# A change to a kernel

A Trainium2 kernel in Tile for eight cores. Each change is traced through the code before it is run; then its result is given, and at the end why.

## The inputs

From the reference program:

~~~python
D_MODEL = 2048
BATCH = 1
SEQ = 256
DEPTH = 1
D_PLE = 256
D_MIX = D_MODEL
POOL_WIDTH = D_MIX // 2
POOL_GROUPS = 4
POOL_GC = POOL_WIDTH // POOL_GROUPS
POOL_WINDOWS = (2, 4, 8, 16)
ATTN_HEADS = 8
HEAD_DIM = 128
ATTN_WIDTH = ATTN_HEADS * HEAD_DIM
IDX_HEADS = 16
IDX_DIM = 64
TOPK_MAX = 256
N_BUCKETS = 32
MAX_DISTANCE = 128
D_FF = 5632
CONV_WIDTH = 3
Q_BLOCK = 128
EPS = 1e-6
IN_SIZES = (POOL_WIDTH, ATTN_WIDTH, ATTN_WIDTH, ATTN_WIDTH,
            IDX_HEADS * IDX_DIM, IDX_DIM, IDX_HEADS)
D_IN = sum(IN_SIZES)
kernel_name = "hymba_pool_dsa_convffn_ple"
_drawn_inputs = setup_float32
def setup_float32(seed: int = 0) -> dict:
    key = jax.random.key(0)
    ks = jax.random.split(key, 20)
    f32 = jnp.float32
    nrm = lambda k, shape, scale: jax.random.normal(k, shape, f32) * scale
    return {
        "x": nrm(ks[0], (BATCH, SEQ, D_MODEL), 1.0),
        "p": nrm(ks[1], (DEPTH, BATCH, SEQ, D_PLE), 1.0),
        "g_mix": 1.0 + nrm(ks[2], (DEPTH, D_MODEL), 0.02),
        "w_in": nrm(ks[3], (DEPTH, D_MODEL, D_IN), D_MODEL ** -0.5),
        "w_pool": nrm(ks[4], (DEPTH, POOL_GROUPS, POOL_GC, POOL_GC), POOL_GC ** -0.5),
        "pool_scale": 1.0 + nrm(ks[5], (DEPTH, POOL_WIDTH), 0.02),
        "rel_bias": nrm(ks[6], (N_BUCKETS, ATTN_HEADS), 0.5),
        "w_out": nrm(ks[7], (DEPTH, D_MIX, D_MODEL), D_MIX ** -0.5),
        "g_ffn": 1.0 + nrm(ks[8], (DEPTH, D_MODEL), 0.02),
        "w_up": nrm(ks[9], (DEPTH, D_MODEL, 2 * D_FF), D_MODEL ** -0.5),
        "conv_w": 1.0 / CONV_WIDTH + nrm(ks[10], (DEPTH, CONV_WIDTH, 2 * D_FF), 0.2),
        "conv_b": nrm(ks[11], (DEPTH, 2 * D_FF), 0.01),
        "w_down": nrm(ks[12], (DEPTH, D_FF, D_MODEL), D_FF ** -0.5),
        "g_ple": 1.0 + nrm(ks[13], (DEPTH, D_MODEL), 0.02),
        "w_ple_gate": nrm(ks[14], (DEPTH, D_MODEL, D_MODEL), D_MODEL ** -0.5),
        "w_ple_proj": nrm(ks[15], (DEPTH, D_PLE, D_MODEL), D_PLE ** -0.5),
        "g_final": 1.0 + nrm(ks[16], (D_MODEL,), 0.02),
    }
def setup_float32(seed=0):
    import zlib
    import numpy as np
    out = dict(_drawn_inputs(seed))
    spreads = {}
    factors = {'g_mix': 2.865,
     'pool_scale': 5.534,
     'g_ffn': 8.0,
     'conv_b': 22.703,
     'g_ple': 64.0,
     'g_final': 8.433}
    for name, (base, spread) in spreads.items():
        noise = np.random.default_rng([zlib.crc32(name.encode()), seed]).standard_normal(out[name].shape)
        drawn = base * np.exp(spread * noise) if base else spread * noise
        out[name] = __import__('jax').numpy.asarray(drawn.astype(out[name].dtype))
    for name, factor in factors.items():
        out[name] = (out[name] * factor).astype(out[name].dtype)
    return out
def setup_inputs():
    return {k: jnp.asarray(v).astype(jnp.bfloat16) for k, v in setup_float32(0).items()}
~~~

## The kernel

This version passes the check below.

~~~python
import math
import numpy as np
import concourse.bass as bass
from concourse import mybir
BF = mybir.dt.bfloat16
FH = mybir.dt.float16
F32 = mybir.dt.float32
AF = mybir.ActivationFunctionType
ALU = mybir.AluOpType
AX = mybir.AxisListType
C = ("core_a", "core_b", "hbm")
G = [list(range(8))]
NEG = -1e30
SENT = -3e38
EPS = 1e-6
def input_shard_spec():
    return {
        "w_pool": (None, ("core_a", "core_b"), None, "hbm"),
        "pool_scale": (None, C),
        "rel_bias": (None, C),
        "w_out": (None, None, C),
        "g_ffn": (None, C),
        "w_down": (None, None, C),
        "g_ple": (None, C),
        "w_ple_gate": (None, None, C),
        "w_ple_proj": (None, None, C),
        "g_final": (C,),
    }
def _t5_bucket(n):
    n = np.maximum(n, 0)
    nf = np.maximum(n, 1).astype(np.float32)
    large = 16 + (np.log(nf / np.float32(16)) / np.float32(math.log(8.0)) * np.float32(16)).astype(np.int32)
    large = np.minimum(large, 31)
    return np.where(n < 16, n, large)
def _bf(a):
    import ml_dtypes
    return np.ascontiguousarray(a.astype(np.float32).astype(ml_dtypes.bfloat16))
def _consts():
    ident = np.eye(128)
    m = np.arange(128)
    e = (m[:, None] % 32 == np.arange(32)[None, :]).astype(np.float32)
    hs = np.zeros((128, 132))
    for h in range(16):
        hs[64 + h, 0:128] = m // 32 == h // 4
        hs[h, 128 + h % 4] = 1.0
    j = np.arange(512)
    dist = 255 - j
    onehot = np.zeros((128, 512))
    b = _t5_bucket(dist)
    for jj in range(511):
        if dist[jj] >= 0:
            onehot[b[jj], jj] = 1.0
        else:
            onehot[32, jj] = 1.0
    shared = np.concatenate([ident, e, onehot, hs], axis=1)
    cm = np.zeros((8, 32, 256))
    s = np.arange(256)
    for r in range(8):
        for a in range(2):
            for p in range(16):
                q = a * 128 + r * 16 + p
                cm[r, a * 16 + p] = np.where(s <= q, -s * 2.0 ** -100, -1e32)
    band = np.zeros((4, 256, 256))
    for g, w in enumerate((2, 4, 8, 16)):
        for t in range(256):
            lo = max(t + 1 - w, 0)
            band[g, lo:t + 1, t] = 1.0 / (t + 1 - lo)
            band[g, t, t] -= 1.0
    return _bf(shared), _bf(cm), _bf(band)
def kernel(tc, ins, outs):
    nc = tc.nc
    import contextlib
    with contextlib.ExitStack() as st:
        sb = st.enter_context(tc.sbuf_pool(name="sb", bufs=1))
        psA = st.enter_context(tc.psum_pool(name="psA", bufs=4))
        psB = st.enter_context(tc.psum_pool(name="psB", bufs=1))
        E = mybir.EngineType
        with tc.manual_schedule(engines={E.PE, E.Activation, E.DVE, E.SP}):
            _body(tc, nc, ins, outs, sb, psA, psB)
def _body(tc, nc, ins, outs, sb, psA, psB):
    c_sh, c_cm, c_band = _consts()
    d_sh = nc.inline_tensor(c_sh, name="c_sh")
    d_cm = nc.inline_tensor(c_cm, name="c_cm")
    d_band = nc.inline_tensor(c_band, name="c_band")
    def T(shape, dt, name, tag=None):
        return sb.tile(shape, dt, name=name, tag=tag or name)
    def mm(out, lhsT, rhs, start, stop):
        return nc.tensor.matmul(out, lhsT=lhsT, rhs=rhs, start=start, stop=stop)
    class Block:
        def __init__(self, stream, outs):
            self.ctx = tc.collective(replica_groups=G, shared_outs=outs, sems=len(outs), stream=stream)
            self.cc = self.ctx.__enter__()
            self.left = list(self.cc.sems)
        def __call__(self, dst, src, pat, kind="repeat", **sizes):
            r = self.left.pop(0)
            n = self.cc.remote_dma_broadcast_einops(dst, src, remote_sem=r, sizes=sizes or None, **{kind: pat})
            self.cc.wait_inc(r, n, acquire=[dst])
            if not self.left:
                self.ctx.__exit__(None, None, None)
            return self.cc.last_trigger
    chain = []
    def bulk(out, in_, depth=4, after=None):
        i = nc.sync.dma_start(out=out, in_=in_)
        deps = [chain[-depth]] if len(chain) >= depth else []
        for d in deps + ([after] if after is not None else []):
            tc.add_manual_dep(i.ins, d.ins.name, mybir.DependencyInfo(
                mybir.DependencyClass.Sync, mybir.DependencyReason.DATA), reason="pace")
        chain.append(i)
        return i
    def parts(t, src, n=2, after=None):
        s = 16 // n
        for i in range(n):
            bulk(t[:, s * i:s * i + s], src[:, s * i:s * i + s], after=after if i == 0 else None)
    xtok = T([128, 2, 2048], BF, "xtok", "big0")
    x2d = ins["x"][0].rearrange("(a p) c -> p a c", p=128)
    rows = T([16, 128], BF, "rows")
    rows2 = T([16, 128], BF, "rows2")
    csh = T([128, 804], BF, "csh")
    rel1 = T([32, 1], BF, "rel1")
    nc.scalar.dma_start(out=csh[:, 0:160], in_=d_sh[:, 0:160])
    nc.scalar.dma_start(out=rows[0:16], in_=ins["g_mix"][0].rearrange("(k p) -> k p", p=128))
    nc.scalar.dma_start(out=rel1[:], in_=ins["rel_bias"][:, :])
    for j in range(4):
        nc.sync.dma_start(out=xtok[:, :, 512 * j:512 * j + 512], in_=x2d[:, :, 512 * j:512 * j + 512])
    pid = nc.sync.partition_id()
    pid_a = nc.scalar.partition_id()
    ident = csh[:, 0:128]
    esel = csh[:, 128:160]
    onehot = csh[0:33, 160:672]
    blk = csh[64:80, 672:800].rearrange("h (j n) -> h j n", j=4)
    hsel = csh[0:16, 800:804]
    win = ins["w_in"][0].rearrange("(k p) c -> p k c", p=128)
    wqi = T([128, 8, 256], BF, "wqi", "h0")
    src = win[:, bass.ds((pid_a % 2) * 8, 8), bass.ds((pid_a // 2) * 256 + 4096, 256)]
    for i in range(2):
        nc.scalar.dma_start(out=wqi[:, 4 * i:4 * i + 4], in_=src[:, 4 * i:4 * i + 4])
    nc.sync.dma_start(out=csh[0:80, 160:804], in_=d_sh[0:80, 160:804])
    wki = T([128, 16, 80], BF, "wki", "wki")
    for i in range(2):
        bulk(wki[:, 8 * i:8 * i + 8], win[:, 8 * i:8 * i + 8, 5120:5200])
    cm = T([32, 256], BF, "cm")
    nc.sync.dma_start(out=cm[:], in_=d_cm[bass.ds(pid, 1)].rearrange("r p s -> (r p) s"))
    wrm = T([128, 256], BF, "wrm", "frow")
    nc.vector.memset(wrm[:], 1.0)
    nc.gpsimd.memset(rows2[:], 0.0)
    ones_f = T([128, 128], F32, "ones_f")
    nc.vector.memset(ones_f[:], 1.0)
    junk = T([128, 2], F32, "junk")
    nc.scalar.copy(junk[:], ones_f[:, 0:2])
    ones_b = T([128, 1], BF, "ones_b")
    nc.vector.memset(ones_b[:], 1.0)
    mhalf = T([128, 2], F32, "mhalf")
    nc.vector.memset(mhalf[:], -0.5)
    relf = T([33, 128], BF, "relf")
    nc.vector.memset(relf[32:33], NEG)
    uts = [T([128, 258], F32, f"u{i}") for i in range(4)]
    for i in range(4):
        nc.gpsimd.memset(uts[i][:, 0:2], 0.0)
    swap = T([64, 64], F32, "swap")
    for h in range(2):
        nc.gpsimd.tensor_copy(swap[:, 32 * h:32 * h + 32], ident[0:64, 32 - 32 * h:64 - 32 * h])
    pid_g = nc.gpsimd.partition_id()
    nc.gpsimd.dma_start(out=rows2[0:2], in_=ins["g_ffn"][0].rearrange("(k p) -> k p", p=128))
    nc.gpsimd.dma_start(out=rows2[2:4], in_=ins["g_ple"][0].rearrange("(k p) -> k p", p=128))
    nc.gpsimd.dma_start(out=rows2[4:5], in_=ins["pool_scale"][:, :])
    crow = T([4, 2, 704], BF, "crow")
    for gv in range(2):
        nc.gpsimd.dma_start(out=crow[0:3, gv], in_=ins["conv_w"][0][:, bass.ds(pid_g * 704 + gv * 5632, 704)])
        nc.gpsimd.dma_start(out=crow[3:4, gv], in_=ins["conv_b"][:, bass.ds(pid_g * 704 + gv * 5632, 704)])
    ps_wrm = psB.tile([128, 256], F32, name="ps_wrm", tag="small")
    def warm(n):
        for _ in range(n):
            mm(ps_wrm[:], wrm[:, 0:128], wrm[:], True, True)
    warm(12)
    wrm2 = T([128, 1], F32, "wrm2")
    gps = psB.tile([128, 16], BF, name="gps", tag="lg")
    gcol = T([128, 16], F32, "gcol")
    gcol2 = T([128, 16], F32, "gcol2")
    gffn = lambda b: gcol2[:, b:1 + b]
    gple = lambda b: gcol2[:, 2 + b:3 + b]
    pscale = gcol2[:, 4:5]
    def rstd_from(ss_ap, name):
        ms = T([128, 2], F32, name + "_ms")
        nc.vector.tensor_scalar(out=ms[:], in0=ss_ap, scalar1=1.0 / 2048, scalar2=EPS, op0=ALU.mult, op1=ALU.add)
        r = T([128, 2], F32, name)
        nc.gpsimd.tensor_tensor(out=r[:], in0=ms[:], in1=mhalf[:], op=ALU.pow)
        return r
    def diag(r, name, act=False):
        dg = T([128, 2, 128], F32, name + "_dg")
        for a in range(2):
            if act:
                nc.scalar.activation(dg[:, a], ident, AF.Copy, scale=r[:, a:a + 1])
            else:
                nc.vector.tensor_scalar(out=dg[:, a], in0=ident, scalar1=r[:, a:a + 1], scalar2=None, op0=ALU.mult)
        return dg
    def bcast_row(dg, name):
        ps = psB.tile([128, 256], F32, name=name + "_ps", tag="small")
        mm(ps[:], ones_f[:], dg[:].rearrange("p a t -> p (a t)"), True, True)
        o = T([128, 256], F32, name)
        nc.vector.tensor_copy(o[:], ps[:])
        return o
    hT = T([128, 16, 256], FH, "hT", "big1")
    sqj = T([128, 4, 1024], BF, "sqj", "big2")
    ss4 = T([128, 2, 2], F32, "ss4")
    for j in range(4):
        ps_t4 = psA.tile([128, 4, 256], BF, name="ps_t4", tag="mm")
        for i in range(4):
            for a in range(2):
                k = 4 * j + i
                nc.tensor.transpose(ps_t4[:, i, 128 * a:128 * a + 128], xtok[:, a, 128 * k:128 * k + 128], ident)
        if j == 0:
            nc.tensor.transpose(gps[:], rows[0:16], ident[0:16, 0:16])
            nc.vector.tensor_copy(gcol[:], gps[:])
        nd = 2
        nc.vector.tensor_tensor(out=hT[:, 4 * j:4 * j + nd], in0=ps_t4[:, 0:nd],
                                in1=gcol[:, 4 * j:4 * j + nd].unsqueeze(2).to_broadcast([128, nd, 256]), op=ALU.mult)
        for i in range(nd, 4):
            nc.scalar.activation(hT[:, 4 * j + i], ps_t4[:, i], AF.Copy, scale=gcol[:, 4 * j + i:4 * j + i + 1])
    nc.vector.tensor_copy(relf[0:32], rel1[:].to_broadcast([32, 128]))
    def square(a, hh, eng):
        xs = xtok[:, a, 1024 * hh:1024 * hh + 1024]
        if eng == "act":
            nc.scalar.activation(sqj[:, 2 * a + hh], xs, AF.Square, accum_out=ss4[:, a, hh:hh + 1])
        else:
            nc.vector.scalar_tensor_tensor(out=sqj[:, 2 * a + hh], in0=xs, scalar=1.0, in1=xs, op0=ALU.mult, op1=ALU.mult,
                                           accum_out=ss4[:, a, hh:hh + 1])
    ps_qi = [psB.tile([128, 256], F32, name=f"ps_qi{cb}", tag=f"acc{cb}") for cb in range(2)]
    warm(5)
    pid_t = nc.tensor.partition_id()
    pid_v = nc.vector.partition_id()
    hown = hT[:, bass.ds((pid_t % 2) * 8, 8), :]
    for k in range(8):
        for cb in range(2):
            t_qi = mm(ps_qi[cb][:], wqi[:, k, 128 * cb:128 * cb + 128], hown[:, k], k == 0, k == 7)
    square(0, 0, "act")
    square(1, 0, "dve")
    qiS = T([128, 8, 2, 2, 16], FH, "qiS")
    nc.vector.tensor_copy(qiS[:, :, 0].rearrange("f s a p -> f a s p"), ps_qi[0][:].rearrange("f (a s p) -> f a s p", a=2, s=8))
    nc.scalar.copy(qiS[:, :, 1].rearrange("f s a p -> f a s p"), ps_qi[1][:].rearrange("f (a s p) -> f a s p", a=2, s=8))
    qi2 = T([128, 8, 2, 32], FH, "qi2")
    msk = T([128, 2, 256], BF, "msk")
    poolT = T([128, 8, 256], BF, "poolT", "pt")
    attT = T([128, 8, 256], BF, "attT", "h4")
    ex1 = Block("a", [qi2[:], msk[:], poolT[:], attT[:]])
    ex1(qi2[:].rearrange("f r c n -> f r (c n)"), qiS[:].rearrange("f s c a p -> f (s c a p)"),
             "R f (S n) -> S f R n", "rearrange", n=64)
    square(0, 1, "act")
    square(1, 1, "dve")
    ss1 = T([128, 2], F32, "ss1")
    wq = T([128, 16, 128], BF, "wq", "h1")
    wk = T([128, 16, 128], BF, "wk", "h2")
    wv = T([128, 16, 128], BF, "wv", "h3")
    wu = T([128, 16, 256], BF, "wu", "big3")
    src = win[:, :, bass.ds((pid // 2) * 256, 256)]
    bulk(wu[:, 0:4], src[:, 0:4])
    bulk(wu[:, 4:8], src[:, 4:8])
    bulk(wu[:, 8:12], src[:, 8:12], after=t_qi)
    bulk(wu[:, 12:16], src[:, 12:16])
    parts(wk, win[:, :, bass.ds(pid * 128 + 2048, 128)], 4)
    ps_ki = psA.tile([80, 256], F32, name="ps_ki", tag="mm")
    for k in range(16):
        mm(ps_ki[:], wki[:, k], hT[:, k], k == 0, k == 15)
    ps_f = psB.tile([128, 512], F32, name="ps_f", tag="lg")
    mm(ps_f[:], relf[:], onehot, True, True)
    frow = T([128, 511], BF, "frow")
    kiT = T([128, 256], FH, "kiT")
    wsel2 = T([16, 4, 2, 16], FH, "wsel2")
    nc.scalar.activation(kiT[64:128], ps_ki[0:64], AF.Copy, scale=1.0 / 32)
    nc.vector.tensor_tensor(out=ss1[:], in0=ss4[:, :, 0], in1=ss4[:, :, 1], op=ALU.add)
    r1 = rstd_from(ss1[:], "r1")
    dg1 = diag(r1, "r1", act=True)
    nc.scalar.copy(frow[:], ps_f[:, 0:511])
    fdram = nc.dram_tensor("fdram", [66048], BF)
    nc.sync.dma_start(out=fdram[0:128 * 511].rearrange("(p j) -> p j", p=128), in_=frow[:])
    parts(wq, win[:, :, bass.ds(pid * 128 + 1024, 128)], 4)
    bias = T([128, 2, 256], BF, "bias")
    for a in range(2):
        off = 255 - 128 * a
        src = fdram[off:off + 510 * 128].rearrange("(p j) -> p j", j=510)[:, 0:256]
        nc.sync.dma_start(out=bias[:, a], in_=src)
    band = T([128, 2, 256], BF, "band")
    bulk(band[:], d_band[bass.ds(pid // 2, 1)].rearrange("g (a p) t -> p (g a) t", p=128))
    wpl = T([128, 2, 128], BF, "wpl")
    bulk(wpl[:], ins["w_pool"][0, 0].rearrange("(a p) d -> p a d", p=128))
    parts(wv, win[:, :, bass.ds(pid * 128 + 3072, 128)], 4)
    xot = T([128, 2, 256], BF, "xot")
    nc.vector.tensor_scalar(out=kiT[0:64], in0=ps_ki[0:64], scalar1=1.0 / 32, scalar2=None, op0=ALU.mult)
    wrow = ps_ki[64:80].rearrange("h (a s p) -> h a s p", a=2, s=8)[:, :, bass.ds(pid_v, 1), :].rearrange("h a s p -> h s a p")
    nc.vector.tensor_tensor(out=wsel2[:].rearrange("h j a p -> h j a p"), in0=wrow.to_broadcast([16, 4, 2, 16]),
                            in1=blk.rearrange("h j (a p) -> h j a p", a=2), op=ALU.mult)
    qi = T([128, 2, 4, 32], FH, "qi")
    qv = qi2[:].rearrange("f (j h) c n -> f h c j n", h=2)
    nc.vector.tensor_tensor(out=qi[:], in0=qv[:, 0], in1=qv[:, 1], op=ALU.add)
    warm(6)
    nc.scalar.copy(wrm2[:], ps_wrm[:, 0:1])
    ps_w = psB.tile([128, 4], F32, name="ps_w", tag="acc1")
    mm(ps_w[:], wsel2[:].rearrange("h j a p -> h (j a p)"), hsel, True, True)
    ew = T([128, 4, 32], FH, "ew")
    nc.vector.tensor_tensor(out=ew[:], in0=esel.unsqueeze(1).to_broadcast([128, 4, 32]),
                            in1=ps_w[:].unsqueeze(2).to_broadcast([128, 4, 32]), op=ALU.mult)
    rl_t = T([128, 4, 256], FH, "rl_t")
    ps_sc = psB.tile([32, 256], F32, name="ps_sc", tag="acc0")
    mm(ps_sc[:], ident[0:32, 0:32], cm[:], True, False)
    pss = []
    for cb in range(2):
        for par in range(2):
            ps_d = psA.tile([128, 256], F32, name="ps_d", tag="mm")
            mm(ps_d[:], qi[64 * par:64 * par + 64, cb].rearrange("f j n -> f (j n)"), kiT[64 * par:64 * par + 64], True, True)
            pss.append(ps_d)
    for g in range(4):
        if g == 1:
            nc.vector.tensor_scalar(out=rl_t[:, g], in0=pss[g][:], scalar1=0.0, scalar2=None, op0=ALU.max)
        else:
            nc.scalar.activation(rl_t[:, g], pss[g][:], AF.Relu)
    r1B = bcast_row(dg1, "r1B")
    for g in (0, 1, 2, 3):
        mm(ps_sc[:], ew[:, g], rl_t[:, g], False, g == 3)
    def proj(w, name, k0, k1, ps=None):
        if ps is None:
            ps = psA.tile([128, 256], F32, name="ps_" + name, tag="mm")
        for k in range(k0, k1):
            mm(ps[:], w[:, k], hT[:, k], k == 0, k == 15)
        return ps
    sc = T([64, 128], F32, "sc")
    scw = T([64, 128], F32, "scw")
    for h in range(2):
        nc.vector.tensor_tensor(out=sc[32 * h:32 * h + 32], in0=ps_sc[:, 128 * h:128 * h + 128],
                                in1=r1B[0:32, 128 * h:128 * h + 128], op=ALU.mult)
    srt = T([64, 64], F32, "srt")
    for i in range(8):
        src = scw if i else sc
        nc.vector.max(srt[:, 8 * i:8 * i + 8], src[:])
        if i < 7:
            t_msk = nc.vector.match_replace(out=scw[:], in_to_replace=srt[:, 8 * i:8 * i + 8], in_values=src[:], imm_value=SENT)
    ps_sw = psB.tile([64, 64], F32, name="ps_sw", tag="acc1")
    ps_u = [psA.tile([128, 256], F32, name="ps_u", tag="mm") for _ in range(2)]
    def u_part(a, k0, k1):
        for k in range(k0, k1):
            mm(ps_u[a][:], hT[:, k, 128 * a:128 * a + 128], wu[:, k], k == 0, k == 15)
    ut = T([128, 2, 256], BF, "ut")
    for a in range(2):
        u_part(a, 0, 16)
        nc.scalar.activation(ut[:, a], ps_u[a][:], AF.Copy, scale=r1[:, a:a + 1])
    ps_k = proj(wk, "k", 0, 13)
    mm(ps_sw[:], swap[:], srt[:], True, True)
    proj(wk, "k", 13, 16, ps_k)
    kTr = T([128, 256], F32, "kTr")
    nc.scalar.copy(kTr[:], ps_k[:])
    kT = T([128, 256], BF, "kT")
    qT = T([128, 256], BF, "qT")
    ps_q = proj(wq, "q", 0, 16)
    nc.scalar.activation(junk[:], mhalf[:], AF.Exp)
    srm = T([64, 64], F32, "srm")
    nc.vector.tensor_tensor(out=srm[:], in0=srt[:], in1=ps_sw[:, ::-1], op=ALU.max)
    thr = T([64, 1], F32, "thr")
    nc.vector.tensor_reduce(out=thr[:], in_=srm[:], axis=AX.X, op=ALU.min)
    mk = T([32, 256], BF, "mk")
    for h in range(2):
        nc.vector.tensor_scalar(out=mk[:, 128 * h:128 * h + 128], in0=sc[32 * h:32 * h + 32],
                                scalar1=thr[32 * h:32 * h + 32, 0:1], scalar2=NEG, op0=ALU.is_lt, op1=ALU.mult)
    ex1(msk[:], mk[:], "R (a p) f -> S (R p) a f", a=2, p=16)
    bulk(xot[:], x2d[:, :, bass.ds(pid * 256, 256)], after=t_msk)
    wo = T([128, 16, 256], BF, "wo")
    wo_src = ins["w_out"][0].rearrange("(k p) c -> p k c", p=128)
    for k in (0, 4, 8, 12):
        bulk(wo[:, k:k + 4], wo_src[:, k:k + 4])
    nc.vector.tensor_tensor(out=kT[:], in0=kTr[:], in1=r1B[:], op=ALU.mult)
    nc.vector.scalar_tensor_tensor(out=qT[:], in0=ps_q[:], scalar=128.0 ** -0.5, in1=r1B[:], op0=ALU.mult, op1=ALU.mult)
    plT = T([128, 2, 256], BF, "plT")
    ps_p = [psA.tile([128, 256], F32, name="ps_p", tag="mm") for _ in range(2)]
    for cb in range(2):
        for a in range(2):
            mm(ps_p[cb][:], ut[:, a, 128 * cb:128 * cb + 128], band[:, a], a == 0, a == 1)
        nc.scalar.copy(plT[:, cb], ps_p[cb][:])
    ps_l = [psB.tile([128, 256], F32, name=f"ps_l{a}", tag=("lg", "acc0")[a]) for a in range(2)]
    for a in range(2):
        n = 128 + 128 * a
        mm(ps_l[a][:, 0:n], qT[:, 128 * a:128 * a + 128], kT[:, 0:n], True, False)
        mm(ps_l[a][:, 0:n], ident, bias[:, a, 0:n], False, False)
    for a in range(2):
        n = 128 + 128 * a
        mm(ps_l[a][:, 0:n], ident, msk[:, a, 0:n], False, True)
    g2ps = psB.tile([128, 16], BF, name="g2ps", tag="small")
    nc.tensor.transpose(g2ps[:], rows2[:], ident[0:16, 0:16])
    nc.vector.tensor_copy(gcol2[:], g2ps[:])
    P = T([128, 2, 256], BF, "P")
    nmx = T([128, 2], F32, "nmx")
    ssum = T([128, 2], F32, "ssum")
    rinv = T([128, 2], F32, "rinv")
    for a in range(2):
        n = 128 + 128 * a
        nc.vector.reduce_max(nmx[:, a:a + 1], ps_l[a][:, 0:n], axis=AX.X, negate=True)
        nc.scalar.activation(P[:, a, 0:n], ps_l[a][:, 0:n], AF.Exp, bias=nmx[:, a:a + 1], accum_out=ssum[:, a:a + 1])
    for a in range(2):
        n = 128 + 128 * a
        nc.vector.reciprocal(rinv[:, a:a + 1], ssum[:, a:a + 1])
        nc.vector.tensor_scalar(out=P[:, a, 0:n], in0=P[:, a, 0:n], scalar1=rinv[:, a:a + 1], scalar2=None, op0=ALU.mult)
    vt = T([128, 2, 128], BF, "vt")
    ps_v = [psA.tile([128, 128], F32, name="ps_v", tag="mm") for _ in range(2)]
    for k in range(16):
        mm(ps_v[0][:], hT[:, k, 0:128], wv[:, k], k == 0, k == 15)
    ps_y = psA.tile([128, 256], F32, name="ps_y", tag="mm")
    for cb in range(2):
        mm(ps_y[:], wpl[:, cb], plT[:, cb], cb == 0, cb == 1)
    yT = T([128, 256], BF, "yT")
    nc.scalar.activation(yT[:], ps_y[:], AF.Copy, scale=pscale)
    ex1(poolT[:], yT[:], "R p f -> S p R f")
    nc.scalar.activation(vt[:, 0], ps_v[0][:], AF.Copy, scale=r1[:, 0:1])
    for k in range(16):
        mm(ps_v[1][:], hT[:, k, 128:256], wv[:, k], k == 0, k == 15)
    nc.vector.tensor_scalar(out=vt[:, 1], in0=ps_v[1][:], scalar1=r1[:, 1:2], scalar2=None, op0=ALU.mult)
    PT = T([128, 2, 256], BF, "PT")
    ps_t = psB.tile([128, 3, 128], BF, name="ps_t", tag="small")
    nc.tensor.transpose(ps_t[:, 0], P[:, 0, 0:128], ident)
    nc.tensor.transpose(ps_t[:, 1], P[:, 1, 0:128], ident)
    nc.tensor.transpose(ps_t[:, 2], P[:, 1, 128:256], ident)
    nc.vector.tensor_copy(PT[:, 0], ps_t[:, 0:2].rearrange("p a t -> p (a t)"))
    nc.scalar.copy(PT[:, 1, 128:256], ps_t[:, 2])
    ps_o = psA.tile([128, 256], F32, name="ps_o", tag="mm")
    mm(ps_o[:], vt[:, 0], PT[:, 0], True, False)
    t_att = mm(ps_o[:, 128:256], vt[:, 1], PT[:, 1, 128:256], False, True)
    aT = T([128, 256], BF, "aT")
    nc.vector.tensor_copy(aT[:], ps_o[:])
    ex1(attT[:], aT[:], "R p f -> S p R f")
    ps_xo = psA.tile([128, 2, 256], BF, name="ps_xo", tag="mm")
    for b in range(2):
        for a in range(2):
            nc.tensor.transpose(ps_xo[:, b, 128 * a:128 * a + 128], xot[:, a, 128 * b:128 * b + 128], ident)
    nc.scalar.activation(junk[:], mhalf[:], AF.Silu)
    xown = T([128, 2, 256], BF, "xown")
    nc.scalar.copy(xown[:], ps_xo[:])
    xog = T([128, 2, 256], F32, "xog")
    for b in range(2):
        nc.scalar.activation(xog[:, b], ps_xo[:, b], AF.Copy, scale=gffn(b))
    x1 = T([128, 2, 256], F32, "x1")
    x1g = T([128, 2, 256], BF, "x1g")
    sq1 = T([128, 2, 256], BF, "sq1")
    x1a = T([128, 2, 8, 256], BF, "x1a", "big2")
    sall2 = T([128, 8, 2], F32, "sall2")
    ex2 = Block("x", [x1a[:, 0], x1a[:, 1], sall2[:]])
    ps_x = [psB.tile([128, 256], F32, name=f"ps_x{b}", tag=f"acc{b}") for b in range(2)]
    for b in range(2):
        for r in range(8):
            mm(ps_x[b][:], wo[:, r, 128 * b:128 * b + 128], poolT[:, r], r == 0, False)
    for b in range(2):
        for r in range(8):
            mm(ps_x[b][:], wo[:, 8 + r, 128 * b:128 * b + 128], attT[:, r], False, r == 7)
        nc.vector.scalar_tensor_tensor(out=x1g[:, b], in0=ps_x[b][:], scalar=gffn(b), in1=xog[:, b], op0=ALU.mult, op1=ALU.add)
        ex2(x1a[:, b], x1g[:, b], "R p f -> S p R f")
        t_x1 = nc.vector.tensor_tensor(out=x1[:, b], in0=ps_x[b][:], in1=xown[:, b], op=ALU.add)
        nc.scalar.activation(sq1[:, b], x1[:, b], AF.Square)
    def local_stats(sq, name):
        ps = psB.tile([128, 2], F32, name=name + "_ps", tag="small")
        for a in range(2):
            for b in range(2):
                mm(ps[:, a:a + 1], sq[:, b, 128 * a:128 * a + 128], ones_b[:], b == 0, b == 1)
        s = T([128, 2], F32, name + "_s")
        nc.vector.tensor_copy(s[:], ps[:])
        return s
    trig = []
    def gather_stats(ex, sall, s, name):
        trig.append(ex(sall[:], s[:], "R p f -> S p R f"))
        tot = T([128, 2], F32, name + "_tot")
        nc.vector.reduce_sum(tot[:], sall[:].rearrange("p r f -> p f r"), axis=AX.X)
        return rstd_from(tot[:], name)
    r2 = gather_stats(ex2, sall2, local_stats(sq1, "r2"), "r2")
    dg2 = diag(r2, "r2")
    t_r2 = trig[-1]
    hloc = T([128, 6, 256], BF, "hloc")
    hall = [T([128, 8, 256], BF, f"hall{i}", f"h{i}") for i in range(5)]
    htail = T([64, 8, 256], BF, "htail", "pt")
    wup = T([128, 2, 8, 2, 704], BF, "wup")
    wup_src = ins["w_up"][0].rearrange("(r b p) c -> p b r c", p=128, b=2)
    wup_n = []
    def wup_load(b, gv, c0, c1):
        for i in range(2):
            gate_on = {1: t_att, 4: t_x1}.get(len(wup_n))
            wup_n.append(0)
            bulk(wup[:, b, 4 * i:4 * i + 4, gv, c0:c1],
                 wup_src[:, b, 4 * i:4 * i + 4, bass.ds(pid * 704 + gv * 5632 + c0, c1 - c0)], after=gate_on)
    for b in range(2):
        for gv in range(2):
            wup_load(b, gv, 0, 256)
    for gv in range(2):
        for b in range(2):
            wup_load(b, gv, 256, 704)
    ptok = T([128, 2, 256], BF, "ptok")
    bulk(ptok[:], ins["p"][0, 0].rearrange("(a p) c -> p a c", p=128))
    wpr = T([128, 2, 256], BF, "wpr")
    bulk(wpr[:], ins["w_ple_proj"][0].rearrange("(k p) c -> p k c", p=128))
    wdn = T([128, 5, 8, 256], BF, "wdn")
    wdt = T([64, 8, 256], BF, "wdt")
    wd_src = ins["w_down"][0].rearrange("(r m) c -> m r c", m=704)
    for b in range(5):
        for hh in range(2):
            bulk(wdn[:, b, 4 * hh:4 * hh + 4], wd_src[128 * b:128 * b + 128, 4 * hh:4 * hh + 4])
    bulk(wdt[:], wd_src[640:704])
    gfin = T([128, 256], BF, "gfin")
    bulk(gfin[:], ins["g_final"][None, :].to_broadcast([128, 256]))
    wg = T([128, 16, 256], BF, "wg", "big3")
    parts(wg, ins["w_ple_gate"][0].rearrange("(k p) c -> p k c", p=128), 4)
    wtl = T([128, 2, 8, 2, 64], BF, "wtl", "wki")
    tc.hold_ready_signals(G, t_r2.ins, stream="h")
    ex3 = Block("h", [h[:] for h in hall] + [htail[:]])
    ps_dn = [psB.tile([128, 256], F32, name=f"ps_dn{b}", tag=f"acc{b}") for b in range(2)]
    def up_w(u, b, r):
        if u < 10:
            return wup[:, b, r, u % 2, 128 * (u // 2):128 * (u // 2) + 128]
        return wtl[:, b, r].rearrange("p g c -> p (g c)")
    ups = {}
    def up_half(u, b):
        if b == 0:
            ups[u] = psA.tile([128, 256], F32, name="ps_up", tag="mm")
        for r in range(8):
            mm(ups[u][:], up_w(u, b, r), x1a[:, b, r], b == 0 and r == 0, b == 1 and r == 7)
    res = {}
    ORDER = (0, 1, 2, 3, 4, 6, 8, 5, 7, 9, 10)
    wcol = lambda u, j: cwt[:, (u % 2) * 5 + u // 2 if u < 10 else 10, j:j + 1]
    accs = {}
    def post_a(u):
        uu = uts[ORDER.index(u) % 4]
        nc.vector.tensor_tensor(out=uu[:, 2:258], in0=ups[u][:], in1=r2B[:], op=ALU.mult)
        a = sb.tile([128, 256], F32, name="a", tag="a", bufs=4)
        nc.scalar.activation(a[:], uu[:, 2:258], AF.Identity, bias=wcol(u, 3), scale=wcol(u, 2))
        accs[u] = a
    def post_b(u):
        uu, a = uts[ORDER.index(u) % 4], accs[u]
        stt = lambda o, i, sc_, i2: nc.vector.scalar_tensor_tensor(out=o, in0=i, scalar=sc_, in1=i2, op0=ALU.mult, op1=ALU.add)
        stt(a[:], uu[:, 1:257], wcol(u, 1), a[:])
        if u < 10:
            stt(a[:], uu[:, 0:256], wcol(u, 0), a[:])
            if u % 2 == 0:
                sg = sb.tile([128, 256], BF, name="sg", tag="sg", bufs=4)
                nc.scalar.activation(sg[:], a[:], AF.Silu)
                res[u] = sg
            else:
                hb = u // 2
                nc.vector.tensor_tensor(out=hloc[:, hb], in0=res[u - 1][:], in1=a[:], op=ALU.mult)
                trig.append(ex3(hall[hb][:], hloc[:, hb], "R p f -> S p R f"))
        else:
            sg = sb.tile([128, 256], BF, name="sg", tag="sg", bufs=4)
            vsh = T([64, 256], F32, "vsh", "frow")
            stt(a[0:64], uu[0:64, 0:256], cwt[0:64, 10, 0:1], a[0:64])
            nc.scalar.activation(sg[0:64], a[0:64], AF.Silu)
            stt(vsh[:], uu[64:128, 0:256], cwt[64:128, 10, 0:1], a[64:128])
            nc.vector.tensor_tensor(out=hloc[0:64, 5], in0=sg[0:64], in1=vsh[:], op=ALU.mult)
            trig.append(ex3(htail[:], hloc[0:64, 5], "R p f -> S p R f"))
    def post(u):
        post_a(u)
        if u > 0:
            post_b(ORDER[ORDER.index(u) - 1])
    ple = T([128, 2, 256], F32, "ple", "rl_t")
    pT = T([128, 2, 256], BF, "pT", "qiS")
    def p_feat():
        ps_pt = psB.tile([128, 2, 256], BF, name="ps_pt", tag="small")
        for k in range(2):
            for a in range(2):
                nc.tensor.transpose(ps_pt[:, k, 128 * a:128 * a + 128], ptok[:, a, 128 * k:128 * k + 128], ident)
        nc.scalar.copy(pT[:], ps_pt[:])
    def ple_tok():
        for a in range(2):
            ps_e = psB.tile([128, 256], F32, name="ps_e", tag=("small", "lg")[a])
            for k in range(2):
                mm(ps_e[:], pT[:, k, 128 * a:128 * a + 128], wpr[:, k], k == 0, k == 1)
            nc.scalar.copy(ple[:, a], ps_e[:])
    for u in range(4):
        up_half(u, 0)
    ctail = T([4, 2, 64], BF, "ctail")
    nc.scalar.copy(ctail[:], crow[:, :, 640:704])
    ps_c = psB.tile([128, 11, 4], BF, name="ps_c", tag="lg")
    for gv in range(2):
        for b in range(5):
            nc.tensor.transpose(ps_c[:, gv * 5 + b], crow[:, gv, 128 * b:128 * b + 128], ident[0:4, 0:4])
    nc.tensor.transpose(ps_c[:, 10], ctail[:].rearrange("j g c -> j (g c)"), ident[0:4, 0:4])
    cwt = T([128, 11, 4], F32, "cwt")
    nc.scalar.copy(cwt[:], ps_c[:])
    up_half(0, 1)
    r2B = bcast_row(dg2, "r2B")
    post(0)
    for u in range(1, 4):
        up_half(u, 1)
        post(u)
    x1gp = T([128, 2, 256], F32, "x1gp", "crow")
    for u in ORDER[4:]:
        up_half(u, 0)
        up_half(u, 1)
        post(u)
        if u == 7:
            nc.vector.tensor_copy(wtl[:], wup[:, :, :, :, 640:704])
        if u == 5:
            p_feat()
        if u == 7:
            ple_tok()
        if u == 4:
            for b in range(2):
                nc.scalar.activation(x1gp[:, b], x1[:, b], AF.Copy, scale=gple(b))
    post_b(10)
    nc.scalar.activation(junk[:], mhalf[:], AF.Sigmoid)
    x2 = T([128, 2, 256], F32, "x2")
    x2g = T([128, 2, 256], BF, "x2g", "kTr")
    sq2 = T([128, 2, 256], BF, "sq2", "qTr")
    x2a = T([128, 2, 8, 256], BF, "x2a", "big0")
    sall3 = T([128, 8, 2], F32, "sall3")
    tc.hold_ready_signals(G, trig[-1].ins, stream="y")
    ex4 = Block("y", [x2a[:, 0], x2a[:, 1], sall3[:]])
    def dn(b, hb):
        for r in range(8):
            if hb < 5:
                mm(ps_dn[b][:], wdn[:, hb, r, 128 * b:128 * b + 128], hall[hb][:, r], hb == 0 and r == 0, False)
            else:
                mm(ps_dn[b][:], wdt[:, r, 128 * b:128 * b + 128], htail[:, r], False, r == 7)
    def dn_out(b):
        nc.vector.scalar_tensor_tensor(out=x2g[:, b], in0=ps_dn[b][:], scalar=gple(b), in1=x1gp[:, b], op0=ALU.mult, op1=ALU.add)
        ex4(x2a[:, b], x2g[:, b], "R p f -> S p R f")
        nc.vector.tensor_tensor(out=x2[:, b], in0=ps_dn[b][:], in1=x1[:, b], op=ALU.add)
        nc.scalar.activation(sq2[:, b], x2[:, b], AF.Square)
    dn(0, 0)
    dn(1, 0)
    for b, hb in [(0, 1), (0, 2), (0, 3), (1, 1), (0, 4), (0, 5)]:
        dn(b, hb)
    dn_out(0)
    for b, hb in [(1, 2), (1, 3), (1, 4), (1, 5)]:
        dn(b, hb)
    dn_out(1)
    identf = T([128, 128], F32, "identf")
    nc.gpsimd.tensor_copy(identf[:], ident)
    x2t = T([128, 2, 256], F32, "x2t", "xog")
    ps_x2 = psB.tile([128, 2, 256], F32, name="ps_x2", tag="lg")
    def x2_tok(b):
        for a in range(2):
            nc.tensor.transpose(ps_x2[:, a, 128 * b:128 * b + 128], x2[:, b, 128 * a:128 * a + 128], identf[:])
    x3g = T([128, 2, 256], BF, "x3g", "ut")
    s3 = T([128, 2], F32, "s3")
    ps_g = [psA.tile([128, 256], F32, name="ps_g", tag="mm") for _ in range(2)]
    def gate(a, b):
        for r in range(8):
            mm(ps_g[a][:], x2a[:, b, r, 128 * a:128 * a + 128], wg[:, 2 * r + b], b == 0 and r == 0, b == 1 and r == 7)
    x2_tok(0)
    gate(0, 0)
    s2 = local_stats(sq2, "r3")
    x2_tok(1)
    nc.scalar.copy(x2t[:], ps_x2[:])
    gate(1, 0)
    r3 = gather_stats(ex4, sall3, s2, "r3")
    gate(0, 1)
    gate(1, 1)
    gt = [T([128, 256], F32, f"gt{a}", ("P", "plT")[a]) for a in range(2)]
    x3 = [T([128, 256], F32, f"x3{a}", ("PT", "sc")[a]) for a in range(2)]
    oall = T([128, 2, 8, 256], BF, "oall", "big1")
    sall4 = T([128, 8, 2], F32, "sall4")
    tc.hold_ready_signals(G, trig[-1].ins, stream="o")
    ex5 = Block("o", [oall[:, 0], sall4[:], oall[:, 1]])
    for a in range(2):
        nc.scalar.activation(gt[a][:], ps_g[a][:], AF.Sigmoid, scale=r3[:, a:a + 1])
    for a in range(2):
        nc.vector.tensor_tensor(out=gt[a][:], in0=gt[a][:], in1=ple[:, a], op=ALU.mult)
        nc.vector.tensor_tensor(out=x3[a][:], in0=gt[a][:], in1=x2t[:, a], op=ALU.add)
        jk = sb.tile([128, 256], BF, name="jk", tag="jk", bufs=2)
        nc.scalar.activation(jk[:], x3[a][:], AF.Square, accum_out=s3[:, a:a + 1])
        nc.vector.tensor_tensor(out=x3g[:, a], in0=x3[a][:], in1=gfin[:], op=ALU.mult)
        if a == 0:
            ex5(oall[:, 0], x3g[:, 0], "R p f -> S p R f")
    r4 = gather_stats(ex5, sall4, s3, "r4")
    ex5(oall[:, 1], x3g[:, 1], "R p f -> S p R f")
    ofin = T([128, 2, 8, 256], BF, "ofin", "big2")
    o2d = outs[0][0].rearrange("(a p) (r f) -> p a r f", p=128, r=8)
    for a in range(2):
        for hh in range(2):
            o, i = ofin[:, a, 4 * hh:4 * hh + 4], oall[:, a, 4 * hh:4 * hh + 4]
            nc.vector.tensor_scalar(out=o, in0=i, scalar1=r4[:, a:a + 1], scalar2=None, op0=ALU.mult)
            nc.sync.dma_start(out=o2d[:, a, 4 * hh:4 * hh + 4], in_=o)
~~~

## The check

Each version is built for the chip and then run in the instruction-level simulator with its race detector on. The run must end, and the outputs must be finite and agree with the reference within bounds. A version can fail by a data race, a semaphore race, a deadlock, NaN or inf, wrong values, a read of memory that it has not written, or a refusal by the build. The simulator fills memory that was never written with NaN and refuses most reads of bytes that still belong to an earlier tile. Tile gives a tile its slot at its first write; tiles of one tag take their slots in the order in which the code first writes them, while other ready work may be reordered; a deadlock over slots is found when the kernel is built.

## Change 1, to the kernel above

~~~diff
--- before.py
+++ after.py
@@ -119,11 +119,15 @@
     rel1 = T([32, 1], BF, "rel1")
     nc.scalar.dma_start(out=csh[:, 0:160], in_=d_sh[:, 0:160])
     nc.scalar.dma_start(out=rows[0:16], in_=ins["g_mix"][0].rearrange("(k p) -> k p", p=128))
-    nc.scalar.dma_start(out=rel1[:], in_=ins["rel_bias"][:, :])
     for j in range(4):
         nc.sync.dma_start(out=xtok[:, :, 512 * j:512 * j + 512], in_=x2d[:, :, 512 * j:512 * j + 512])
     pid = nc.sync.partition_id()
+    mhalf = T([128, 2], F32, "mhalf")
+    nc.vector.memset(mhalf[:], -0.5)
+    junk = T([128, 2], F32, "junk")
+    nc.scalar.copy(junk[:], mhalf[:])
     pid_a = nc.scalar.partition_id()
+    pid_t = nc.tensor.partition_id()
     ident = csh[:, 0:128]
     esel = csh[:, 128:160]
     onehot = csh[0:33, 160:672]
@@ -134,10 +138,11 @@
     src = win[:, bass.ds((pid_a % 2) * 8, 8), bass.ds((pid_a // 2) * 256 + 4096, 256)]
     for i in range(2):
         nc.scalar.dma_start(out=wqi[:, 4 * i:4 * i + 4], in_=src[:, 4 * i:4 * i + 4])
-    nc.sync.dma_start(out=csh[0:80, 160:804], in_=d_sh[0:80, 160:804])
     wki = T([128, 16, 80], BF, "wki", "wki")
     for i in range(2):
         bulk(wki[:, 8 * i:8 * i + 8], win[:, 8 * i:8 * i + 8, 5120:5200])
+    nc.sync.dma_start(out=csh[0:80, 160:804], in_=d_sh[0:80, 160:804])
+    nc.sync.dma_start(out=rel1[:], in_=ins["rel_bias"][:, :])
     cm = T([32, 256], BF, "cm")
     nc.sync.dma_start(out=cm[:], in_=d_cm[bass.ds(pid, 1)].rearrange("r p s -> (r p) s"))
     wrm = T([128, 256], BF, "wrm", "frow")
@@ -145,12 +150,9 @@
     nc.gpsimd.memset(rows2[:], 0.0)
     ones_f = T([128, 128], F32, "ones_f")
     nc.vector.memset(ones_f[:], 1.0)
-    junk = T([128, 2], F32, "junk")
-    nc.scalar.copy(junk[:], ones_f[:, 0:2])
     ones_b = T([128, 1], BF, "ones_b")
     nc.vector.memset(ones_b[:], 1.0)
-    mhalf = T([128, 2], F32, "mhalf")
-    nc.vector.memset(mhalf[:], -0.5)
+    pid_v = nc.vector.partition_id()
     relf = T([33, 128], BF, "relf")
     nc.vector.memset(relf[32:33], NEG)
     uts = [T([128, 258], F32, f"u{i}") for i in range(4)]
@@ -216,7 +218,6 @@
                                 in1=gcol[:, 4 * j:4 * j + nd].unsqueeze(2).to_broadcast([128, nd, 256]), op=ALU.mult)
         for i in range(nd, 4):
             nc.scalar.activation(hT[:, 4 * j + i], ps_t4[:, i], AF.Copy, scale=gcol[:, 4 * j + i:4 * j + i + 1])
-    nc.vector.tensor_copy(relf[0:32], rel1[:].to_broadcast([32, 128]))
     def square(a, hh, eng):
         xs = xtok[:, a, 1024 * hh:1024 * hh + 1024]
         if eng == "act":
@@ -226,14 +227,17 @@
                                            accum_out=ss4[:, a, hh:hh + 1])
     ps_qi = [psB.tile([128, 256], F32, name=f"ps_qi{cb}", tag=f"acc{cb}") for cb in range(2)]
     warm(5)
-    pid_t = nc.tensor.partition_id()
-    pid_v = nc.vector.partition_id()
+    nc.scalar.copy(wrm2[:], ps_wrm[:, 0:1])
+    for hh in range(2):
+        square(0, hh, "act")
+        square(1, hh, "dve")
     hown = hT[:, bass.ds((pid_t % 2) * 8, 8), :]
     for k in range(8):
         for cb in range(2):
             t_qi = mm(ps_qi[cb][:], wqi[:, k, 128 * cb:128 * cb + 128], hown[:, k], k == 0, k == 7)
-    square(0, 0, "act")
-    square(1, 0, "dve")
+    ss1 = T([128, 2], F32, "ss1")
+    nc.vector.tensor_tensor(out=ss1[:], in0=ss4[:, :, 0], in1=ss4[:, :, 1], op=ALU.add)
+    r1 = rstd_from(ss1[:], "r1")
     qiS = T([128, 8, 2, 2, 16], FH, "qiS")
     nc.vector.tensor_copy(qiS[:, :, 0].rearrange("f s a p -> f a s p"), ps_qi[0][:].rearrange("f (a s p) -> f a s p", a=2, s=8))
     nc.scalar.copy(qiS[:, :, 1].rearrange("f s a p -> f a s p"), ps_qi[1][:].rearrange("f (a s p) -> f a s p", a=2, s=8))
@@ -244,9 +248,8 @@
     ex1 = Block("a", [qi2[:], msk[:], poolT[:], attT[:]])
     ex1(qi2[:].rearrange("f r c n -> f r (c n)"), qiS[:].rearrange("f s c a p -> f (s c a p)"),
              "R f (S n) -> S f R n", "rearrange", n=64)
-    square(0, 1, "act")
-    square(1, 1, "dve")
-    ss1 = T([128, 2], F32, "ss1")
+    dg1 = diag(r1, "r1", act=True)
+    nc.vector.tensor_copy(relf[0:32], rel1[:].to_broadcast([32, 128]))
     wq = T([128, 16, 128], BF, "wq", "h1")
     wk = T([128, 16, 128], BF, "wk", "h2")
     wv = T([128, 16, 128], BF, "wv", "h3")
@@ -263,36 +266,20 @@
     ps_f = psB.tile([128, 512], F32, name="ps_f", tag="lg")
     mm(ps_f[:], relf[:], onehot, True, True)
     frow = T([128, 511], BF, "frow")
-    kiT = T([128, 256], FH, "kiT")
+    kiT = [T([64 + 64 * i, 256], FH, f"kiT{i}") for i in range(2)]
+    r1B_ps = psB.tile([128, 256], F32, name="r1B_ps", tag="small")
+    mm(r1B_ps[:], ones_f[:], dg1[:].rearrange("p a t -> p (a t)"), True, True)
+    r1B = T([128, 256], F32, "r1B")
     wsel2 = T([16, 4, 2, 16], FH, "wsel2")
-    nc.scalar.activation(kiT[64:128], ps_ki[0:64], AF.Copy, scale=1.0 / 32)
-    nc.vector.tensor_tensor(out=ss1[:], in0=ss4[:, :, 0], in1=ss4[:, :, 1], op=ALU.add)
-    r1 = rstd_from(ss1[:], "r1")
-    dg1 = diag(r1, "r1", act=True)
-    nc.scalar.copy(frow[:], ps_f[:, 0:511])
-    fdram = nc.dram_tensor("fdram", [66048], BF)
-    nc.sync.dma_start(out=fdram[0:128 * 511].rearrange("(p j) -> p j", p=128), in_=frow[:])
-    parts(wq, win[:, :, bass.ds(pid * 128 + 1024, 128)], 4)
-    bias = T([128, 2, 256], BF, "bias")
-    for a in range(2):
-        off = 255 - 128 * a
-        src = fdram[off:off + 510 * 128].rearrange("(p j) -> p j", j=510)[:, 0:256]
-        nc.sync.dma_start(out=bias[:, a], in_=src)
-    band = T([128, 2, 256], BF, "band")
-    bulk(band[:], d_band[bass.ds(pid // 2, 1)].rearrange("g (a p) t -> p (g a) t", p=128))
-    wpl = T([128, 2, 128], BF, "wpl")
-    bulk(wpl[:], ins["w_pool"][0, 0].rearrange("(a p) d -> p a d", p=128))
-    parts(wv, win[:, :, bass.ds(pid * 128 + 3072, 128)], 4)
-    xot = T([128, 2, 256], BF, "xot")
-    nc.vector.tensor_scalar(out=kiT[0:64], in0=ps_ki[0:64], scalar1=1.0 / 32, scalar2=None, op0=ALU.mult)
+    nc.scalar.activation(kiT[1][64:128], ps_ki[0:64], AF.Copy, scale=1.0 / 32)
+    nc.scalar.copy(r1B[:], r1B_ps[:])
+    nc.vector.tensor_scalar(out=kiT[0][0:64], in0=ps_ki[0:64], scalar1=1.0 / 32, scalar2=None, op0=ALU.mult)
+    qi = T([128, 2, 4, 32], FH, "qi")
+    qv = qi2[:].rearrange("f (j h) c n -> f h c j n", h=2)
+    nc.vector.tensor_tensor(out=qi[:], in0=qv[:, 0], in1=qv[:, 1], op=ALU.add)
     wrow = ps_ki[64:80].rearrange("h (a s p) -> h a s p", a=2, s=8)[:, :, bass.ds(pid_v, 1), :].rearrange("h a s p -> h s a p")
     nc.vector.tensor_tensor(out=wsel2[:].rearrange("h j a p -> h j a p"), in0=wrow.to_broadcast([16, 4, 2, 16]),
                             in1=blk.rearrange("h j (a p) -> h j a p", a=2), op=ALU.mult)
-    qi = T([128, 2, 4, 32], FH, "qi")
-    qv = qi2[:].rearrange("f (j h) c n -> f h c j n", h=2)
-    nc.vector.tensor_tensor(out=qi[:], in0=qv[:, 0], in1=qv[:, 1], op=ALU.add)
-    warm(6)
-    nc.scalar.copy(wrm2[:], ps_wrm[:, 0:1])
     ps_w = psB.tile([128, 4], F32, name="ps_w", tag="acc1")
     mm(ps_w[:], wsel2[:].rearrange("h j a p -> h (j a p)"), hsel, True, True)
     ew = T([128, 4, 32], FH, "ew")
@@ -305,14 +292,13 @@
     for cb in range(2):
         for par in range(2):
             ps_d = psA.tile([128, 256], F32, name="ps_d", tag="mm")
-            mm(ps_d[:], qi[64 * par:64 * par + 64, cb].rearrange("f j n -> f (j n)"), kiT[64 * par:64 * par + 64], True, True)
+            mm(ps_d[:], qi[64 * par:64 * par + 64, cb].rearrange("f j n -> f (j n)"), kiT[par][64 * par:64 * par + 64], True, True)
             pss.append(ps_d)
     for g in range(4):
         if g == 1:
             nc.vector.tensor_scalar(out=rl_t[:, g], in0=pss[g][:], scalar1=0.0, scalar2=None, op0=ALU.max)
         else:
             nc.scalar.activation(rl_t[:, g], pss[g][:], AF.Relu)
-    r1B = bcast_row(dg1, "r1B")
     for g in (0, 1, 2, 3):
         mm(ps_sc[:], ew[:, g], rl_t[:, g], False, g == 3)
     def proj(w, name, k0, k1, ps=None):
@@ -321,6 +307,21 @@
         for k in range(k0, k1):
             mm(ps[:], w[:, k], hT[:, k], k == 0, k == 15)
         return ps
+    nc.scalar.copy(frow[:], ps_f[:, 0:511])
+    fdram = nc.dram_tensor("fdram", [66048], BF)
+    nc.sync.dma_start(out=fdram[0:128 * 511].rearrange("(p j) -> p j", p=128), in_=frow[:])
+    parts(wq, win[:, :, bass.ds(pid * 128 + 1024, 128)], 4)
+    bias = T([128, 2, 256], BF, "bias")
+    for a in range(2):
+        off = 255 - 128 * a
+        src = fdram[off:off + 510 * 128].rearrange("(p j) -> p j", j=510)[:, 0:256]
+        nc.sync.dma_start(out=bias[:, a], in_=src)
+    band = T([128, 2, 256], BF, "band")
+    bulk(band[:], d_band[bass.ds(pid // 2, 1)].rearrange("g (a p) t -> p (g a) t", p=128))
+    wpl = T([128, 2, 128], BF, "wpl")
+    bulk(wpl[:], ins["w_pool"][0, 0].rearrange("(a p) d -> p a d", p=128))
+    parts(wv, win[:, :, bass.ds(pid * 128 + 3072, 128)], 4)
+    xot = T([128, 2, 256], BF, "xot")
     sc = T([64, 128], F32, "sc")
     scw = T([64, 128], F32, "scw")
     for h in range(2):
@@ -341,9 +342,9 @@
     for a in range(2):
         u_part(a, 0, 16)
         nc.scalar.activation(ut[:, a], ps_u[a][:], AF.Copy, scale=r1[:, a:a + 1])
-    ps_k = proj(wk, "k", 0, 13)
+    ps_k = proj(wk, "k", 0, 10)
     mm(ps_sw[:], swap[:], srt[:], True, True)
-    proj(wk, "k", 13, 16, ps_k)
+    proj(wk, "k", 10, 16, ps_k)
     kTr = T([128, 256], F32, "kTr")
     nc.scalar.copy(kTr[:], ps_k[:])
     kT = T([128, 256], BF, "kT")
@@ -383,6 +384,12 @@
     g2ps = psB.tile([128, 16], BF, name="g2ps", tag="small")
     nc.tensor.transpose(g2ps[:], rows2[:], ident[0:16, 0:16])
     nc.vector.tensor_copy(gcol2[:], g2ps[:])
+    ps_y = psA.tile([128, 256], F32, name="ps_y", tag="mm")
+    for cb in range(2):
+        mm(ps_y[:], wpl[:, cb], plT[:, cb], cb == 0, cb == 1)
+    yT = T([128, 256], BF, "yT")
+    nc.scalar.activation(yT[:], ps_y[:], AF.Copy, scale=pscale)
+    ex1(poolT[:], yT[:], "R p f -> S p R f")
     P = T([128, 2, 256], BF, "P")
     nmx = T([128, 2], F32, "nmx")
     ssum = T([128, 2], F32, "ssum")
@@ -399,16 +406,9 @@
     ps_v = [psA.tile([128, 128], F32, name="ps_v", tag="mm") for _ in range(2)]
     for k in range(16):
         mm(ps_v[0][:], hT[:, k, 0:128], wv[:, k], k == 0, k == 15)
-    ps_y = psA.tile([128, 256], F32, name="ps_y", tag="mm")
-    for cb in range(2):
-        mm(ps_y[:], wpl[:, cb], plT[:, cb], cb == 0, cb == 1)
-    yT = T([128, 256], BF, "yT")
-    nc.scalar.activation(yT[:], ps_y[:], AF.Copy, scale=pscale)
-    ex1(poolT[:], yT[:], "R p f -> S p R f")
     nc.scalar.activation(vt[:, 0], ps_v[0][:], AF.Copy, scale=r1[:, 0:1])
-    for k in range(16):
-        mm(ps_v[1][:], hT[:, k, 128:256], wv[:, k], k == 0, k == 15)
-    nc.vector.tensor_scalar(out=vt[:, 1], in0=ps_v[1][:], scalar1=r1[:, 1:2], scalar2=None, op0=ALU.mult)
+    for k in range(8):
+        mm(ps_v[1][:], hT[:, k, 128:256], wv[:, k], k == 0, False)
     PT = T([128, 2, 256], BF, "PT")
     ps_t = psB.tile([128, 3, 128], BF, name="ps_t", tag="small")
     nc.tensor.transpose(ps_t[:, 0], P[:, 0, 0:128], ident)
@@ -416,6 +416,9 @@
     nc.tensor.transpose(ps_t[:, 2], P[:, 1, 128:256], ident)
     nc.vector.tensor_copy(PT[:, 0], ps_t[:, 0:2].rearrange("p a t -> p (a t)"))
     nc.scalar.copy(PT[:, 1, 128:256], ps_t[:, 2])
+    for k in range(8, 16):
+        mm(ps_v[1][:], hT[:, k, 128:256], wv[:, k], False, k == 15)
+    nc.vector.tensor_scalar(out=vt[:, 1], in0=ps_v[1][:], scalar1=r1[:, 1:2], scalar2=None, op0=ALU.mult)
     ps_o = psA.tile([128, 256], F32, name="ps_o", tag="mm")
     mm(ps_o[:], vt[:, 0], PT[:, 0], True, False)
     t_att = mm(ps_o[:, 128:256], vt[:, 1], PT[:, 1, 128:256], False, True)
~~~

### Trace

1. Hunks in order.
 - The `rel1` load moves from the ACT queue to SP. `mhalf` and `junk` move up, and `junk` now copies `mhalf`. `pid_t` moves up.
 - The `csh[0:80,160:804]` load moves behind the two `wki` loads.
 - The old `junk`/`mhalf` lines go, and `pid_v` moves up.
 - `relf[0:32]` moves below the first `ex1`.
 - The `wrm2` copy (PSUM tag `small`) and all four `square` calls move before the `ps_qi` loop. `ss1` and `r1` move before `qiS`, and `dg1` after `ex1`.
 - `kiT` becomes two tiles, [64,256] and [128,256]. `r1B_ps` (tag `small`) is written directly and copied on ACT. `qi` precedes `wsel2`, and `warm(6)` goes.
 - `frow`, `fdram`, the `wq` loads, `bias`, `band`, `wpl`, `wv` and `xot` move below the score matmuls.
 - The `ps_k` split moves from 13 to 10.
 - `ps_y`, `yT` and the `poolT` exchange move before the softmax. `ps_v[1]` is split at k = 8 around the `P` transposes.

2. Names first. `mhalf` is written by `nc.vector.memset(mhalf[:], -0.5)` just before `nc.scalar.copy(junk[:], mhalf[:])`; both tiles are [128,2] F32, and Tile adds the wait. `rstd_from` reads `mhalf` far later. `pid_t` and `pid_v` precede `hown` and `wrow`, each on its own engine. `ss1`, `r1`, `dg1`, `frow`, `xot` and `r1B` each keep one definition ahead of their uses: `ss1` before `rstd_from(ss1[:], "r1")`, and `r1B` before `sc`.

3. SP order is now xtok×4, wki×2, csh rest, rel1, cm, wu 0:4, 4:8, 8:12 (after `t_qi`), 12:16, wk×4, `fdram`, wq×4, bias×2, band, wpl, wv×4. Could `t_qi` need something behind it on SP? It needs `wqi` from the ACT queue, `hT` from xtok, and `gcol` from `rows` on ACT. All are issued elsewhere or earlier. The wki loads are chain entries 0 and 1, so moving plain DMAs past them leaves `chain[-4]` unchanged.

4. `rel1`: its reader `nc.vector.tensor_copy(relf[0:32], rel1[:]...)` sits on DVE before `mm(ps_f[:], relf[:], onehot...)` on PE. Row 32 comes from the earlier memset of `relf[32:33]`. So all 33 rows of lhsT are written before the matmul, and rel1's load does not wait for DVE. `onehot` lies in the moved csh load, ahead of its reader too.

5. Does holding `frow` back starve a DMA? `frow` follows the `rl_t` activations on ACT, so SP now waits at `fdram` for `qi2`, that is, for the peers' first exchange. Each core calls `ex1` before the `wu` loads, hence before this wait in program order. The exchange's source is `qiS`, from `ps_qi`, which needs nothing behind `fdram`. The score chain needs `kiT`, `qi`, `ew`, `cm` and `ident`, whose loads all precede `fdram`. PE reaches `wq` only in `ps_q`, after the scores, so the queue has no cycle. The printed code does not show which engine triggers the exchange, but its place in program order is ahead.

6. Bias contents: `fdram` receives 128·511 = 65408 elements. The highest element read is 255 + 127·510 + 255 = 65280, inside. Write and reads keep their order in the code, and the DRAM dependency between them is the one Tile tracks by access.

7. Tag `small`: `ps_wrm` is written by 12 + 5 matmuls and read by the moved `nc.scalar.copy(wrm2[:], ps_wrm[:, 0:1])`. No `warm` call follows, so `r1B_ps` is the next first write and waits for that copy. ACT reaches the copy after the `hT` activations, which need only `ps_t4` and `gcol`. `r1B_ps` is then read by `nc.scalar.copy(r1B[:], r1B_ps[:])`, long before `g2ps` takes the bank. `wrm` shares tag `frow`; its last reader is now the five-matmul warm, before `frow` is written.

8. DVE around the squares: square(1,0), square(1,1), ss1 add, ms, then the `qiS` copy. The ss1 add needs all four `ss4` columns; ACT issues square(0,0) and square(0,1) after the wrm2 copy, before its own `qiS` half. The GpSimd `pow` needs `ms` and `mhalf`. ACT's `dg1` follows its `qiS` copy and waits for `r1`, whose producers do not depend on ACT later than the squares. No loop arises.

9. `kiT`: `kiT[1]` is [128,256] and only rows 64:128 are written, by ACT from `ps_ki[0:64]`. `kiT[0]` is [64,256], rows 0:64 by DVE. Matmul par = 0 reads `kiT[0][0:64]` with `qi[0:64]`; par = 1 reads `kiT[1][64:128]` with `qi[64:128]`. Rows 0:63 of `kiT[1]` stay unwritten; is any read? The slice `kiT[par][64 * par:64 * par + 64]` never names them. Start partitions match between the operands.

10. ACT and DVE both read `ps_ki`. The Trainium skill's PSUM page counts even two reads of one bank and quadrant as a collision, so order is required; Tile serializes same-bank accesses by two engines within a tensor. This covers the two `kiT` reads and the `wrow` read of rows 64:80.

11. psA has four slots. ps_t4 takes 0..3, ps_ki 0, ps_d 1, 2, 3, and the fourth ps_d needs ps_ki released. Its last reader is the `wsel2` product, now behind `qi` on DVE. DVE must get there without PE passing ps_d: `qi` waits on the exchange only, and `ps_w` precedes ps_d on PE. `ew` comes after. That closes.

12. Later: ps_u×2, ps_k, ps_q, ps_p×2, ps_y, ps_v[0], ps_v[1], ps_o. With four slots, ps_y follows ps_k (released by `kTr`), ps_v[0] follows ps_q (released by `qT`), ps_v[1] follows ps_p[0], ps_o follows ps_p[1] (both released by `plT`). Each releasing line stands earlier on ACT or DVE and does not wait on the new holder.

13. `yT` reads `pscale`, column 4 of `gcol2`, written on DVE just above. `ps_y` needs `wpl`, which is ahead of the `t_msk`-gated `xot` on SP. The Block pops its semaphores in the order qi2, msk, poolT, attT, and the calls keep that order.

14. ps_v[1]: k = 0 starts, k = 15 stops. Between the halves come transposes into `ps_t` in tag `small`. The PSUM page says first_mm, or a 2-byte transpose, clears bits only in its own bank, and tags `small` and `mm` are separate banks. The partial sum survives. DVE copies `PT` before `vt[:, 1]`, needing only `ps_t`, so PE's second half does not wait on `vt`. For ps_k, k runs 0..9 then 10..15, with `ps_sw` in `acc1` between.

15. Space: `kiT` grows by 512 bytes per partition. The printed tiles total about 201,500 bytes against roughly 212,900, so more than 5 KiB remains.

16. Weighing: arithmetic is unchanged, every moved read follows its writer, and slot orders stay acyclic. The riskiest new access is the later `frow` store, which holds SP until the first exchange; the placement of `ex1` and of every score input's load before it closes it. The forecast is a pass, with residual risk in the unprinted exchange machinery.

Verdict before the run: it passes the check (chance of passing: 90 in 100).

### Result

The version passed the check.

## Why change 1 passed

A near version deadlocked:

~~~text
concourse.bass_interp.DeadlockException: Deadlock detected!
Tile r1B_ps_321 (needed by I-322, InstMatmult from kernel.py::88) is waiting for a slot of tag 'small' of pool 'psB' (bufs=1); all of that tag's slots are held by ps_wrm_168.
If the tiles on a line above must be live at the same time, raise bufs= for their tag or give some of them another tag.
Core 0, ins I-326, InstTensorCopy from kernel.py::274 deadlocked waiting for instruction I-322, InstMatmult from kernel.py::88 to complete in instruction I-326
Core 0, ins I-332, InstMatmult from kernel.py::88 deadlocked waiting for instruction I-322, InstMatmult from kernel.py::88 to start in instruction I-332
[cut]
~~~

From that version to this one:

~~~diff
--- before.py
+++ after.py
@@ -228,4 +228,5 @@
     ps_qi = [psB.tile([128, 256], F32, name=f"ps_qi{cb}", tag=f"acc{cb}") for cb in range(2)]
     warm(5)
+    nc.scalar.copy(wrm2[:], ps_wrm[:, 0:1])
     for hh in range(2):
         square(0, hh, "act")
@@ -307,5 +308,4 @@
             mm(ps[:], w[:, k], hT[:, k], k == 0, k == 15)
         return ps
-    nc.scalar.copy(wrm2[:], ps_wrm[:, 0:1])
     nc.scalar.copy(frow[:], ps_f[:, 0:511])
     fdram = nc.dram_tensor("fdram", [66048], BF)
~~~

In the passing version, `r1B_ps` takes tag `small` of `psB` (bufs=1) after `ps_wrm`. It can have the bank only once the last reader of `ps_wrm`, `nc.scalar.copy(wrm2[:], ps_wrm[:, 0:1])`, is done. That copy stands straight after `warm(5)` on ACT. Before it ACT has only earlier work such as the `hT` activations, and none of that needs `r1B_ps`.

The near version has the same copy after the score matmuls, just before the `frow` copy. ACT then meets `nc.scalar.copy(r1B[:], r1B_ps[:])` first, and the `rl_t` activations too. The `r1B` copy needs I-322, I-322 needs the bank, and the bank needs a `wrm2` copy queued behind the `r1B` copy: a cycle.

The message names I-322, `r1B_ps_321`, tag `small` and the holder `ps_wrm_168`. I-326 comes from line 274, which by the diffs' line numbers is the `r1B` copy in the near version; I-332 is another matmul issued through `mm` (line 88), numbered after I-322.

In the starting kernel the `wrm2` copy stood ahead of `bcast_row(dg1, "r1B")`, so the bank was free by then.

The deciding rule comes from the message and the code: with one slot per tag, on an engine whose order `tc.manual_schedule` fixes, the holder's last reader must not be queued behind a user of the next tile. The build found the deadlock, so no program reached a chip.

The trace in hindsight. Step 7 decided it: it found that `r1B_ps` "waits for that copy", and checked what ACT must pass before reaching the copy. The counts recompute: 12 + 5 warm matmuls, 65408 elements in `fdram`, a highest read of 65280, and the four-slot rotation of tag `mm`.

Step 5 rests on lines not printed, the engine that triggers the exchange, and says so. The pass settles that doubt for this program in the simulator, along with the slot orders of steps 11 and 12. Step 16 named the `frow` store as the riskiest access; the near version's run shows that the tag `small` order breaks if the `wrm2` copy stands behind the `r1B` copy on ACT.

To carry over. When a change moves a tile's first write earlier under a tag with bufs=1, check that the previous holder's last reader stands, on an engine whose order `tc.manual_schedule` fixes, ahead of every instruction that depends on the new tile.
